# Second-layer FFN down-projection: half of the output columns moved to a token-major form, with a reworked final norm and store

A Trainium2 kernel in Tile, reviewed for correctness before it was run.

## The reference

~~~python
import math
import jax, jax.numpy as jnp
from jax import lax
import numpy as np
D_MODEL = 1024
BATCH = 1
SEQ = 256
DEPTH = 2
N_A_LAYERS = DEPTH // 2
N_B_LAYERS = DEPTH - N_A_LAYERS
POOL_WINDOWS = (2, 4, 8, 16)
N_POOL_GROUPS = len(POOL_WINDOWS)
POOL_GROUP = D_MODEL // N_POOL_GROUPS
HEAD_DIM = 64
N_HEADS = D_MODEL // HEAD_DIM
MOBA_BLOCK = 256
MOBA_TOPK = 3
Q_BLOCK = 128
NUM_BUCKETS = 32
MAX_DISTANCE = 128
D_FF = -(-8 * D_MODEL // (3 * 256)) * 256
EPS = 1e-6
kernel_name = 'yoco_pool_moba_hybrid'
def rmsnorm(x, g):
    xf = x.astype(jnp.float32)
    y = xf * lax.rsqrt(jnp.mean(xf * xf, axis=-1, keepdims=True) + EPS)
    return (y * g.astype(jnp.float32)).astype(x.dtype)
def pool_mixer(h, w, scale):
    B, T, D = h.shape
    hf = h.astype(jnp.float32)
    csum = jnp.concatenate([jnp.zeros((B, 1, D), jnp.float32), jnp.cumsum(hf, axis=1)], axis=1)
    t = jnp.arange(T)
    outs = []
    for g, win in enumerate(POOL_WINDOWS):
        sl = slice(g * POOL_GROUP, (g + 1) * POOL_GROUP)
        start = jnp.maximum(t + 1 - win, 0)
        cnt = (t + 1 - start).astype(jnp.float32)
        window_sum = csum[:, 1:, sl] - jnp.take(csum[:, :, sl], start, axis=1)
        outs.append(window_sum / cnt[None, :, None] - hf[:, :, sl])
    d = jnp.stack(outs, axis=2).astype(h.dtype)
    y = jnp.einsum('btgc,gce->btge', d, w).reshape(B, T, D)
    return y * scale
def swiglu(h, w_gate_up, w_down):
    gu = h @ w_gate_up
    gate, up = jnp.split(gu, 2, axis=-1)
    return (jax.nn.silu(gate) * up) @ w_down
def rel_bucket(n):
    max_exact = NUM_BUCKETS // 2
    nf = jnp.maximum(n, max_exact).astype(jnp.float32)
    large = max_exact + (jnp.log(nf / max_exact) / math.log(MAX_DISTANCE / max_exact)
                         * (NUM_BUCKETS - max_exact)).astype(jnp.int32)
    large = jnp.minimum(large, NUM_BUCKETS - 1)
    return jnp.where(n < max_exact, n, large)
def shared_kv(x, g, w_kv):
    B, T, D = x.shape
    h = rmsnorm(x, g)
    kv = h @ w_kv
    k, v = jnp.split(kv, 2, axis=-1)
    n_blocks = -(-T // MOBA_BLOCK)
    pad = n_blocks * MOBA_BLOCK - T
    def to_blocks(a):
        a = a.reshape(B, T, N_HEADS, HEAD_DIM).transpose(0, 2, 1, 3)
        a = jnp.pad(a, ((0, 0), (0, 0), (0, pad), (0, 0)))
        return a.reshape(B, N_HEADS, n_blocks, MOBA_BLOCK, HEAD_DIM)
    k_blocks = to_blocks(k)
    v_blocks = to_blocks(v)
    k_mean = jnp.mean(k_blocks.astype(jnp.float32), axis=3).astype(k_blocks.dtype)
    return k_blocks, v_blocks, k_mean
def moba_attention(q, k_blocks, v_blocks, k_mean, rel_bias):
    B, T = q.shape[0], q.shape[1]
    n_q = T // Q_BLOCK
    n_blocks = k_blocks.shape[2]
    topk = min(MOBA_TOPK, n_blocks)
    scale = HEAD_DIM ** -0.5
    h_idx = jnp.arange(N_HEADS)[:, None, None]
    bias_t = rel_bias.T.astype(jnp.float32)
    q_blocks = q.transpose(0, 2, 1, 3).reshape(B, N_HEADS, n_q, Q_BLOCK, HEAD_DIM)
    q_blocks = q_blocks.transpose(0, 2, 1, 3, 4).reshape(B * n_q, N_HEADS, Q_BLOCK, HEAD_DIM)
    b_idx = jnp.repeat(jnp.arange(B), n_q)
    qb_idx = jnp.tile(jnp.arange(n_q), B)
    j_blk = jnp.arange(MOBA_BLOCK)
    def step(args):
        qblk, b, qb = args
        kb = k_blocks[b]
        vb = v_blocks[b]
        km = k_mean[b]
        qs = qb * Q_BLOCK
        own = qs // MOBA_BLOCK
        qpos = qs + jnp.arange(Q_BLOCK)
        gate = jnp.einsum('hqd,hnd->hqn', qblk, km).astype(jnp.float32)
        gate = jnp.where(jnp.arange(n_blocks)[None, None, :] < own, gate, -jnp.inf)
        _, sel = lax.top_k(gate, topk)
        sel_valid = jnp.arange(topk) < jnp.minimum(own, topk)
        k_sel = kb[h_idx, sel]
        v_sel = vb[h_idx, sel]
        s_sel = jnp.einsum('hqd,hqkjd->hqkj', qblk, k_sel).astype(jnp.float32) * scale
        kpos_sel = sel[..., None] * MOBA_BLOCK + j_blk
        k_own = lax.dynamic_index_in_dim(kb, own, axis=1, keepdims=False)
        v_own = lax.dynamic_index_in_dim(vb, own, axis=1, keepdims=False)
        s_own = jnp.einsum('hqd,hjd->hqj', qblk, k_own).astype(jnp.float32) * scale
        kpos_own = own * MOBA_BLOCK + j_blk
        L_sel = topk * MOBA_BLOCK
        s = jnp.concatenate([s_sel.reshape(N_HEADS, Q_BLOCK, L_sel), s_own], axis=-1)
        kpos = jnp.concatenate([kpos_sel.reshape(N_HEADS, Q_BLOCK, L_sel),
                                jnp.broadcast_to(kpos_own[None, None, :], (N_HEADS, Q_BLOCK, MOBA_BLOCK))], axis=-1)
        valid_sel = jnp.broadcast_to(sel_valid[None, None, :, None], (N_HEADS, Q_BLOCK, topk, MOBA_BLOCK)).reshape(N_HEADS, Q_BLOCK, L_sel)
        valid_own = jnp.broadcast_to(kpos_own[None, None, :] <= qpos[None, :, None], (N_HEADS, Q_BLOCK, MOBA_BLOCK))
        valid = jnp.concatenate([valid_sel, valid_own], axis=-1)
        bucket = rel_bucket(jnp.maximum(qpos[None, :, None] - kpos, 0))
        bias = bias_t[h_idx, bucket]
        s = jnp.where(valid, s + bias, -jnp.inf)
        p = jax.nn.softmax(s, axis=-1).astype(vb.dtype)
        p_sel = p[..., :L_sel].reshape(N_HEADS, Q_BLOCK, topk, MOBA_BLOCK)
        p_own = p[..., L_sel:]
        return (jnp.einsum('hqkj,hqkjd->hqd', p_sel, v_sel)
                + jnp.einsum('hqj,hjd->hqd', p_own, v_own))
    o = lax.map(step, (q_blocks, b_idx, qb_idx))
    o = o.reshape(B, n_q, N_HEADS, Q_BLOCK, HEAD_DIM).transpose(0, 1, 3, 2, 4)
    return o.reshape(B, T, D_MODEL)
def setup_inputs(seed: int = 0) -> dict:
    key = jax.random.key(seed)
    ks = jax.random.split(key, 14)
    f32 = jnp.float32
    nrm = lambda k, shape: jax.random.normal(k, shape, f32)
    x = nrm(ks[0], (BATCH, SEQ, D_MODEL))
    norm_mixer = 1.0 + 0.05 * nrm(ks[1], (DEPTH, D_MODEL))
    norm_ffn = 1.0 + 0.05 * nrm(ks[2], (DEPTH, D_MODEL))
    pool_w = nrm(ks[3], (N_A_LAYERS, N_POOL_GROUPS, POOL_GROUP, POOL_GROUP)) * POOL_GROUP ** -0.5
    pool_scale = 1.0 + 0.05 * nrm(ks[4], (N_A_LAYERS, D_MODEL))
    kv_norm = 1.0 + 0.05 * nrm(ks[5], (D_MODEL,))
    w_kv = nrm(ks[6], (D_MODEL, 2 * D_MODEL)) * D_MODEL ** -0.5
    w_q = nrm(ks[7], (N_B_LAYERS, D_MODEL, D_MODEL)) * D_MODEL ** -0.5
    w_o = nrm(ks[8], (N_B_LAYERS, D_MODEL, D_MODEL)) * D_MODEL ** -0.5
    rel_bias = 0.5 * nrm(ks[9], (NUM_BUCKETS, N_HEADS))
    w_gate_up = nrm(ks[10], (DEPTH, D_MODEL, 2 * D_FF)) * D_MODEL ** -0.5
    w_down = nrm(ks[11], (DEPTH, D_FF, D_MODEL)) * D_FF ** -0.5
    final_norm = 1.0 + 0.05 * nrm(ks[12], (D_MODEL,))
    return {'x': x, 'norm_mixer': norm_mixer, 'norm_ffn': norm_ffn, 'pool_w': pool_w,
            'pool_scale': pool_scale, 'kv_norm': kv_norm, 'w_kv': w_kv, 'w_q': w_q, 'w_o': w_o,
            'rel_bias': rel_bias, 'w_gate_up': w_gate_up, 'w_down': w_down, 'final_norm': final_norm}
def reference(x, norm_mixer, norm_ffn, pool_w, pool_scale, kv_norm, w_kv, w_q, w_o,
              rel_bias, w_gate_up, w_down, final_norm):
    B, T, D = x.shape
    k_blocks = v_blocks = k_mean = None
    for layer in range(DEPTH):
        if layer < N_A_LAYERS:
            x = x + pool_mixer(rmsnorm(x, norm_mixer[layer]), pool_w[layer], pool_scale[layer])
        else:
            j = layer - N_A_LAYERS
            if j == 0:
                k_blocks, v_blocks, k_mean = shared_kv(x, kv_norm, w_kv)
            h = rmsnorm(x, norm_mixer[layer])
            q = (h @ w_q[j]).reshape(B, T, N_HEADS, HEAD_DIM)
            o = moba_attention(q, k_blocks, v_blocks, k_mean, rel_bias)
            x = x + o @ w_o[j]
        x = x + swiglu(rmsnorm(x, norm_ffn[layer]), w_gate_up[layer], w_down[layer])
    return rmsnorm(x, final_norm)
_drawn_inputs = setup_inputs
def setup_inputs(seed=0):
    import zlib
    import numpy as np
    out = dict(_drawn_inputs(seed))
    spreads = {}
    factors = {'kv_norm': 5.049}
    for name, (base, spread) in spreads.items():
        noise = np.random.default_rng([zlib.crc32(name.encode()), seed]).standard_normal(out[name].shape)
        drawn = base * np.exp(spread * noise) if base else spread * noise
        out[name] = __import__('jax').numpy.asarray(drawn.astype(out[name].dtype))
    for name, factor in factors.items():
        out[name] = (out[name] * factor).astype(out[name].dtype)
    return out
~~~

## The kernel before

This version passed the check below.

~~~python
from contextlib import ExitStack
import concourse.bass as bass
import concourse.tile as tile
from concourse import mybir
from concourse.masks import make_identity
from concourse._compat import with_exitstack
F32 = mybir.dt.float32
F32R = mybir.dt.float32r
AF = mybir.ActivationFunctionType
ALU = mybir.AluOpType
P = 128
T = 256
D = 1024
KT = D // P
DFF = 2816
FT = DFF // P
HEADS = 16
PAIRS = HEADS // 2
WINDOWS = (2, 4, 8, 16)
EPS = 1e-6
MASKED = -1.0e30
CH = 1024
RAWS, HALVES = 6, 5
LEAD = 3
URGENT = 100
BESIDE = (4, 0, 5, 0, 6, 0, 7)
WARM = 11
V_MIX0, V_MIX1, V_FFN0, V_FFN1, V_SCALE, V_KV, V_FINAL = range(7)
@with_exitstack
def yoco_kernel(ctx, tc, xT, vecs, pool_w, kq, wv, wo, rel_bias, gu, dn, band, onehot, mask, out):
    nc = tc.nc
    const = ctx.enter_context(tc.tile_pool(name="const", bufs=1))
    wpool = ctx.enter_context(tc.tile_pool(name="wpool", bufs=3))
    work = ctx.enter_context(tc.tile_pool(name="work", bufs=2))
    dram = ctx.enter_context(tc.tile_pool(name="dram", bufs=1, space=bass.MemoryType.DRAM))
    psum = ctx.enter_context(tc.tile_pool(name="psum", bufs=8, space=bass.MemoryType.PSUM))
    def bank():
        return psum.tile([P, 512], F32, name="bank", tag="bank")
    x = const.tile([P, KT, T], F32, name="x")
    vec = const.tile([P, 7, KT], F32, name="vec")
    def load(src, cols):
        raw = wpool.tile([P, CH], F32, name="raw", tag="raw", bufs=RAWS)
        nc.sync.dma_start(raw[:, :cols], src)
        return raw
    def split(raw, cols):
        hi = wpool.tile([P, CH], F32R, name="whi", tag="whi", bufs=HALVES)
        lo = wpool.tile([P, CH], F32R, name="wlo", tag="wlo", bufs=HALVES)
        nc.scalar.activation(hi[:, :cols], raw[:, :cols], AF.Copy)
        nc.vector.tensor_tensor(lo[:, :cols], raw[:, :cols], hi[:, :cols].bitcast(F32), op=ALU.subtract)
        return hi, lo
    def mm3(o, w, a, first, last):
        (wh, wl), (ah, al) = w, a
        nc.tensor.matmul(o, wh, ah, start=first, stop=False)
        nc.tensor.matmul(o, wh, al, start=False, stop=False)
        nc.tensor.matmul(o, wl, ah, start=False, stop=last)
    def mm2(o, w, a, first, last):
        wh, wl = w
        nc.tensor.matmul(o, wh, a.rearrange("p a t -> p (a t)"), start=first, stop=False)
        nc.tensor.matmul(o[:, :T], wl, a[:, 0, :], start=False, stop=last)
    def pieces(name, key, src):
        n = src.shape[-1]
        return [(name, (key, i), src[:, i * CH:min((i + 1) * CH, n)], min(CH, n - i * CH)) for i in range(-(-n // CH))]
    plan = []
    for name, count, src in (("gu0", FT, gu[0]), ("dn0", KT, dn[0]), ("wv", 2, wv), ("kq", PAIRS, kq), ("wo", KT, wo),
                             ("gu1", FT, gu[1]), ("dn1", KT, dn[1])):
        for key in range(count):
            plan += pieces(name, key, src[key])
    plan[:2 * LEAD] = sorted(plan[:2 * LEAD], key=lambda c: (2 * c[1][0] + 4 * c[1][1], c[1][0]))
    raws, ready = {}, {}
    at = {"load": 0, "split": 0}
    def fetch(n):
        while at["load"] < min(n, len(plan)):
            name, key, src, cols = plan[at["load"]]
            raws[at["load"]] = load(src, cols)
            at["load"] += 1
    def prepare(n):
        while at["split"] < min(n, len(plan)):
            i = at["split"]
            name, key, src, cols = plan[i]
            ready[name, key] = split(raws.pop(i), cols)
            at["split"] += 1
            fetch(at["split"] + RAWS)
    used = {"n": 0}
    def weights(name, key):
        i = used["n"]
        assert plan[i][:2] == (name, key), (plan[i][:2], name, key)
        used["n"] += 1
        prepare(i + HALVES)
        return ready.pop((name, key))
    big_f32 = const.tile([P, 2 * FT * T], F32, name="early", tag="big")
    pw, pwg, z, xsq = (big_f32[:, i * 2048:(i + 1) * 2048] for i in range(4))
    bands = big_f32[:, 8192:8192 + 4 * 272].rearrange("p (g c) -> p g c", g=4)
    for kind, g in ("x", 0), ("w", 0), ("x", 1), ("x", 2), ("w", 1), ("x", 3), ("w", 2), ("w", 3):
        if kind == "x":
            nc.sync.dma_start(x[:, 2 * g:2 * g + 2, :], xT[:, 2 * g:2 * g + 2, :])
            if g == 0:
                nc.sync.dma_start(vec, vecs)
        else:
            nc.sync.dma_start(pw[:, g * 512:(g + 1) * 512], pool_w[:, g * 512:(g + 1) * 512])
            if g == 2:
                nc.sync.dma_start(bands, band)
    fetch(RAWS)
    ones = const.tile([P, P], F32, name="ones")
    nc.vector.memset(ones, 1.0)
    mean1 = const.tile([P, 1], F32, name="mean1")
    nc.vector.memset(mean1, 1.0 / D)
    mhalf = const.tile([P, 2], F32, name="mhalf")
    nc.vector.memset(mhalf, -0.5)
    ident = const.tile([P, P], F32, name="ident")
    make_identity(nc, ident)
    warm = bank()
    for i in range(WARM):
        nc.tensor.matmul(warm[:, :P], ones, ones, start=True, stop=True)
    act = {s: const.tile([P, KT, 2, T], F32R, name=f"act{s}") for s in "ab"}
    act_hi, act_lo = ({s: act[s][:, :, i] for s in "ab"} for i in range(2))
    def rcol(mean, tag):
        v = work.tile([P, 2], F32, name="rv", tag="rv")
        nc.vector.tensor_scalar(v, mean, EPS, None, op0=ALU.add)
        r = const.tile([P, 2], F32, name=f"r_{tag}")
        nc.gpsimd.tensor_tensor(r, v, mhalf, op=ALU.pow)
        return r
    def stats_mean(acc):
        c = bank()
        for t in range(2):
            nc.tensor.matmul(c[:, t:t + 1], acc[:, t * P:(t + 1) * P], mean1, start=True, stop=True)
        return c[:, :2]
    def broadcast(r, tag):
        dg = work.tile([P, 2, P], F32, name="dg", tag="dg", bufs=1)
        for t in range(2):
            nc.vector.tensor_scalar(dg[:, t, :], ident, r[:, t:t + 1], None, op0=ALU.mult)
        c = bank()
        nc.tensor.matmul(c[:, :T], ones, dg.rearrange("p a b -> p (a b)"), start=True, stop=True)
        return c[:, :T]
    acc = {}
    def square(tag, m, eng=None):
        sq = work.tile([P, T], F32, name="sq", tag="sq")
        if m == 0:
            sq = acc[tag] = work.tile([P, T], F32, name="acc", tag="acc")
        nc.scalar.activation(sq, x[:, m, :], AF.Square)
        if m:
            (eng or nc.vector).tensor_tensor(acc[tag], acc[tag], sq, op=ALU.add)
    def split_x(m, v, s):
        g = vec[:, v, m:m + 1]
        nc.scalar.activation(act_hi[s][:, m, :], x[:, m, :], AF.Copy, scale=g)
        nc.vector.scalar_tensor_tensor(act_lo[s][:, m, :], x[:, m, :], g, act_hi[s][:, m, :].bitcast(F32),
                                       op0=ALU.mult, op1=ALU.subtract)
    def big():
        return const.tile([P, FT, 2, T], F32R, name="big", tag="big")
    za = [[bank() for _ in range(2)] for _ in range(2)]
    zs = z.rearrange("p (g t e) -> p g t e", g=4, t=2)
    def projected(g):
        for k in (2 * g, 2 * g + 1):
            s = slice(k * T, (k + 1) * T)
            nc.vector.tensor_scalar(pwg[:, s], pw[:, s], vec[:, V_MIX0, k:k + 1], None, op0=ALU.mult)
        for t in range(2):
            for k in (2 * g, 2 * g + 1):
                nc.tensor.matmul(za[g // 2][t][:, g % 2 * T:(g % 2 + 1) * T], x[:, k, t * P:(t + 1) * P], pwg[:, k * T:(k + 1) * T],
                                 start=(k % 2 == 0), stop=(k % 2 == 1))
    def scaled(g):
        for t in range(2):
            nc.scalar.activation(zs[:, g, t, :], za[g // 2][t][:, g % 2 * T:(g % 2 + 1) * T], AF.Copy, scale=r0[:, t:t + 1])
    projected(0)
    projected(1)
    for g in range(4):
        s = slice(g * 512, (g + 1) * 512)
        nc.scalar.activation(xsq[:, s], x[:, 2 * g:2 * g + 2, :].rearrange("p a b -> p (a b)"), AF.Square)
        if g:
            nc.vector.tensor_tensor(xsq[:, :512], xsq[:, :512], xsq[:, s], op=ALU.add)
    nc.vector.tensor_tensor(xsq[:, :T], xsq[:, :T], xsq[:, T:2 * T], op=ALU.add)
    r0 = rcol(stats_mean(xsq[:, :T]), "mix0")
    projected(2)
    scaled(0)
    scaled(1)
    def mixed(m):
        g, es = m // 2, slice(m % 2 * P, m % 2 * P + P)
        y = bank()
        nc.tensor.matmul(y[:, :P], zs[:, g, 0, es], bands[:, g, :P], start=True, stop=True)
        nc.tensor.matmul(y[:, P:T], zs[:, g, 1, es], bands[:, g, 144:272], start=True, stop=False)
        nc.tensor.matmul(y[:, P:P + 16], zs[:, g, 0, es], bands[:, g, P:144], start=False, stop=True)
        with tc.high_priority(URGENT):
            nc.vector.scalar_tensor_tensor(x[:, m, :], y[:, :T], vec[:, V_SCALE, m:m + 1], x[:, m, :], op0=ALU.mult, op1=ALU.add)
            split_x(m, V_FFN0, "b")
        square("ffn0", m, nc.gpsimd)
    def bias_table():
        rb = work.tile([P, 6 * P], F32, name="rb", tag="pr")[:32, :HEADS]
        oh = work.tile([P, 6 * P], F32, name="oh", tag="pr")[:32, :384]
        mk = work.tile([P, 6 * P], F32, name="mk", tag="sn")[:HEADS, :384]
        nc.gpsimd.dma_start(rb, rel_bias)
        nc.gpsimd.dma_start(oh, onehot)
        nc.gpsimd.dma_start(mk, mask)
        c = bank()
        nc.tensor.matmul(c[:HEADS, :384], rb, oh, start=True, stop=True)
        row = work.tile([P, 6 * P], F32, name="row", tag="sn")[:HEADS, :384]
        nc.vector.tensor_tensor(row, c[:HEADS, :384], mk, op=ALU.add)
        rows = dram.tile([HEADS, 16, 384], F32, name="rows")
        nc.gpsimd.dma_start(rows, row.unsqueeze(1).to_broadcast([HEADS, 16, 384]))
        return rows
    def spread(rows):
        table = const.tile([P, HEADS, T], F32, name="table", tag="table")
        src = rows[0:HEADS, 0:16, 0:384]
        for a in range(0, P, 16):
            nc.gpsimd.dma_start(table[a:a + 16], bass.AP(tensor=src.tensor, offset=src.offset + 127 - a,
                                                         ap=[[383, 16], [16 * 384, HEADS], [1, T]]))
        return table
    def ffn(l, s, tag, after, step=lambda n: None):
        hid = big()
        hh, hl = hid[:, :, 0], hid[:, :, 1]
        R = work.tile([P, T], F32, name="R", tag="R", bufs=1)
        def gated(j, a):
            t = work.tile([P, 2, T], F32, name="ev", tag="ev")
            sg = work.tile([P, T], F32, name="sg", tag="sg")
            for u in range(2):
                nc.scalar.activation(t[:, u, :], a[u][:, T:], AF.Copy)
                nc.vector.tensor_tensor(t[:, u, :], a[u][:, :T], t[:, u, :], op=ALU.add)
                nc.vector.tensor_tensor(t[:, u, :], t[:, u, :], R, op=ALU.mult)
            nc.scalar.activation(sg, t[:, 0, :], AF.Silu)
            h = work.tile([P, T], F32, name="h", tag="h")
            nc.vector.tensor_tensor(h, sg, t[:, 1, :], op=ALU.mult)
            nc.scalar.activation(hh[:, j, :], h, AF.Copy)
            nc.vector.tensor_tensor(hl[:, j, :], h, hh[:, j, :].bitcast(F32), op=ALU.subtract)
        order = [(j, k) for j in range(FT) for k in range(KT)]
        if l == 0:
            order.sort(key=lambda c: (c[1] + 2 * c[0], c[0]) if c[0] < LEAD else (99, *c))
        tiles, w = {}, {}
        stats = (0, KT - 1) if l == 0 else (1, 1)
        scale = (2, KT - 3) if l == 0 else (2, 0)
        done, r = [], None
        for n, (j, k) in enumerate(order):
            step(n)
            if k == 0:
                tiles[j] = [bank(), bank()]
            if k % 4 == 0:
                w[j] = weights(f"gu{l}", (j, k // 4))
            wh, wl = w[j]
            for u in range(2):
                c = slice(k % 4 * T + u * P, k % 4 * T + (u + 1) * P)
                mm2(tiles[j][u], (wh[:, c], wl[:, c]), act[s][:, k], k == 0, k == KT - 1)
            if (j, k) == stats:
                r = rcol(stats_mean(acc[tag]), tag)
            if (j, k) == scale:
                nc.scalar.activation(R, broadcast(r, tag), AF.Copy)
                r = R
            if k == KT - 1:
                done.append(j)
            while r is R and done:
                jj = done.pop(0)
                gated(jj, tiles.pop(jj))
        for m in range(KT):
            a = bank()
            for k in range(FT):
                if k % 8 == 0:
                    wh, wl = weights(f"dn{l}", (m, k // 8))
                c = slice(k % 8 * P, (k % 8 + 1) * P)
                if m == KT - 1 and l == 1:
                    mm3(a[:, :T], (wh[:, c], wl[:, c]), (hh[:, k, :], hl[:, k, :]), k == 0, k == FT - 1)
                else:
                    mm2(a, (wh[:, c], wl[:, c]), hid[:, k], k == 0, k == FT - 1)
            if not (m == KT - 1 and l == 1):
                nc.vector.tensor_tensor(x[:, m, :], a[:, T:], x[:, m, :], op=ALU.add)
            nc.vector.tensor_tensor(x[:, m, :], a[:, :T], x[:, m, :], op=ALU.add)
            after(m)
    def after0(m):
        split_x(m, V_KV, "a")
        split_x(m, V_MIX1, "b")
        square("mix1", m)
    state = {}
    def step0(n):
        if n == 0:
            mixed(0)
            mixed(1)
            prepare(2)
            projected(3)
            scaled(2)
            scaled(3)
            mixed(2)
            mixed(3)
        elif n <= len(BESIDE) and BESIDE[n - 1]:
            mixed(BESIDE[n - 1])
        elif n == 4 * KT:
            state["rows"] = bias_table()
        elif n == 8 * KT:
            state["table"] = spread(state["rows"])
    ffn(0, "b", "ffn0", after0, step0)
    table = state["table"]
    flat = big().rearrange("p a b c -> p (a b c)")
    vparts = [flat[:, i * 2048:(i + 1) * 2048].rearrange("p (t c) -> p t c", t=2) for i in range(2)]
    oparts = [flat[:, 4096 + i * 2048:4096 + (i + 1) * 2048].rearrange("p (q t) -> p q t", q=PAIRS) for i in range(2)]
    kparts = [[flat[:, 8192 + (2 * i + j) * 512:8192 + (2 * i + j + 1) * 512] for j in range(2)] for i in range(2)]
    for tl in kparts[0] + kparts[1]:
        nc.gpsimd.memset(tl[:64, T:].bitcast(F32), 0.0)
        nc.gpsimd.memset(tl[64:, :T].bitcast(F32), 0.0)
    va = [[bank(), bank()] for _ in range(2)]
    for h in range(2):
        for i in range(4):
            wh, wl = weights("wv", (h, i))
            if (h, i) == (0, 2):
                r1 = rcol(stats_mean(acc["mix1"]), "mix1")
            if (h, i) == (1, 0):
                rb = broadcast(r1, "mix1")
                R2 = work.tile([P, 2, T], F32, name="R2", tag="R2", bufs=1)
                nc.scalar.activation(R2[:, 0, :], rb, AF.Copy)
                nc.scalar.activation(R2[:, 1, :], rb, AF.Copy, scale=0.125)
            for kk in range(2):
                k = 2 * i + kk
                c = slice(kk * 512, (kk + 1) * 512)
                for t in range(2):
                    ts = slice(t * P, (t + 1) * P)
                    mm3(va[h][t], (act_hi["a"][:, k, ts], act_lo["a"][:, k, ts]), (wh[:, c], wl[:, c]), k == 0, k == KT - 1)
        for t in range(2):
            vh, vl = (v[:, t, h * 512:(h + 1) * 512] for v in vparts)
            nc.scalar.activation(vh, va[h][t], AF.Copy, scale=r1[:, t:t + 1])
            nc.vector.scalar_tensor_tensor(vl, va[h][t], r1[:, t:t + 1], vh.bitcast(F32), op0=ALU.mult, op1=ALU.subtract)
    kqs, probs, proj, kqw = {}, {}, {}, [None]
    def project(p, ks):
        if ks[0] == 0:
            proj[p] = [bank(), bank()]
        a = proj[p]
        for k in ks:
            if k % 4 == 0:
                kqw[0] = weights("kq", (p, k // 4))
            wh, wl = kqw[0]
            for u, s in enumerate("ab"):
                c = slice(k % 4 * T + u * P, k % 4 * T + (u + 1) * P)
                mm3(a[u][:, :T], (wh[:, c], wl[:, c]), (act_hi[s][:, k, :], act_lo[s][:, k, :]), k == 0, k == KT - 1)
        if ks[-1] != KT - 1:
            return
        t = work.tile([P, 2, T], F32, name="ev", tag="ev")
        q = [work.tile([P, T], F32R, name=f"q{s}", tag=f"q{s}") for s in "hl"]
        ks = kparts[p % 2]
        with tc.high_priority(URGENT):
            for u in (1, 0):
                nc.vector.tensor_tensor(t[:, u, :], a[u][:, :T], R2[:, u, :], op=ALU.mult)
            parts = [(q[0], q[1], t[:, 1, :])]
            for f, c in ((slice(0, 64), slice(0, T)), (slice(64, P), slice(T, 2 * T))):
                parts.append((ks[0][f, c], ks[1][f, c], t[f, 0, :]))
            for hi, lo, src in parts:
                nc.scalar.activation(hi, src, AF.Copy)
            for hi, lo, src in parts:
                nc.vector.tensor_tensor(lo, src, hi.bitcast(F32), op=ALU.subtract)
        kqs[p] = q, ks
    def scores(p):
        (qh, ql), (kh, kl) = kqs.pop(p)
        a = [bank(), bank()]
        kh0, kl0 = (v.rearrange("p (b k) -> p b k", b=2)[:, :, :P] for v in (kh, kl))
        mm3(a[0][:, :T], (qh[:, :P], ql[:, :P]), (kh0, kl0), True, True)
        mm3(a[1], (qh[:, P:], ql[:, P:]), (kh, kl), True, True)
        sn = work.tile([P, 2, 3 * P], F32, name="sn", tag="sn")
        pr = work.tile([P, 2, 3 * P], F32, name="pr", tag="pr")
        mx = work.tile([P, 2, 2], F32, name="mx", tag="mx")
        sm = work.tile([P, 2, 2], F32, name="sm", tag="sm")
        iv = work.tile([P, 2, 2], F32, name="iv", tag="iv")
        cols = (slice(0, P), slice(P, 3 * P))
        with tc.high_priority(URGENT):
            for b in range(2):
                h = 2 * p + b
                for t, (src, add) in enumerate(((a[0][:, b * P:(b + 1) * P], table[:, h, P:T]), (a[1][:, b * T:(b + 1) * T], table[:, h, :]))):
                    nc.vector.tensor_tensor_reduce(sn[:, b, cols[t]], src, add, -1.0, 3.0e38, ALU.add, ALU.min, mx[:, b, t:t + 1])
            for b in range(2):
                for t in range(2):
                    nc.scalar.activation(pr[:, b, cols[t]], sn[:, b, cols[t]], AF.Exp, bias=mx[:, b, t:t + 1], scale=-1.0,
                                         accum_out=sm[:, b, t:t + 1])
            nc.vector.reciprocal(iv, sm)
            for b in range(2):
                for t in range(2):
                    nc.gpsimd.tensor_scalar(pr[:, b, cols[t]], pr[:, b, cols[t]], iv[:, b, t:t + 1], 1.0, op0=ALU.mult, op1=ALU.mult)
        probs[p] = pr
    pts = {}
    def turn(p):
        pr = probs.pop(p)
        c = [bank(), bank()]
        ph, pl = (work.tile([P, 2, 3 * P], F32R, name=f"p{s}", tag=f"p{s}", bufs=1) for s in "hl")
        for b in range(2):
            for i in range(3):
                nc.tensor.transpose(c[b][:, i * P:(i + 1) * P], pr[:, b, i * P:(i + 1) * P], ident)
        with tc.high_priority(URGENT):
            for b in range(2):
                nc.scalar.activation(ph[:, b, :], c[b][:, :3 * P], AF.Copy)
                nc.vector.tensor_tensor(pl[:, b, :], c[b][:, :3 * P], ph[:, b, :].bitcast(F32), op=ALU.subtract)
        pts[p] = ph, pl
    def values(p):
        ph, pl = pts.pop(p)
        o = bank()
        ob = o.rearrange("p (b q) -> p b q", b=2)
        for t, ks, dst in ((0, slice(0, T), ob), (1, slice(T, 3 * P), ob[:, :, P:])):
            vh, vl = (v[:, t, p * P:(p + 1) * P] for v in vparts)
            mm3(dst, (vh, vl), (ph[:, :, ks], pl[:, :, ks]), t == 0, t == 1)
        with tc.high_priority(URGENT):
            fs = [slice(64 * b, 64 * b + 64) for b in range(2)]
            for b, f in enumerate(fs):
                nc.scalar.activation(oparts[0][f, p, :], ob[f, b, :], AF.Copy)
            for b, f in enumerate(fs):
                nc.vector.tensor_tensor(oparts[1][f, p, :], ob[f, b, :], oparts[0][f, p, :].bitcast(F32), op=ALU.subtract)
    wos, wo_out = {}, {}
    def attend(ms, ks):
        for k in ks:
            for m in ms:
                if m not in wos:
                    wos[m] = weights("wo", (m, 0))
                    wo_out[m] = bank()
                c = slice(k * P, (k + 1) * P)
                mm3(wo_out[m][:, :T], (wos[m][0][:, c], wos[m][1][:, c]), (oparts[0][:, k, :], oparts[1][:, k, :]),
                    k == 0, k == PAIRS - 1)
                if k == PAIRS - 1:
                    with tc.high_priority(URGENT):
                        nc.vector.tensor_tensor(x[:, m, :], wo_out[m][:, :T], x[:, m, :], op=ALU.add)
                        split_x(m, V_FFN1, "a")
                    square("ffn1", m)
    for p in range(PAIRS):
        cut = 4 if p > 2 else 6
        project(p, range(cut))
        if p >= 3:
            values(p - 3)
        if p >= 1:
            scores(p - 1)
        if p >= 2:
            turn(p - 2)
        project(p, range(cut, KT))
    attend((0,), range(5))
    values(PAIRS - 3)
    turn(PAIRS - 2)
    scores(PAIRS - 1)
    attend((0,), (5,))
    attend((1,), range(6))
    values(PAIRS - 2)
    attend((2,), range(6))
    turn(PAIRS - 1)
    attend((3,), range(6))
    values(PAIRS - 1)
    attend((0, 1, 2, 3), (6,))
    attend((0, 1, 2, 3), (7,))
    for m in range(4, KT):
        attend((m,), range(KT))
    last = const.tile([P, 2, KT, T], F32, name="last", tag="table")
    xg, yt = last[:, 0], last[:, 1].rearrange("p k t -> p (k t)").rearrange("p (t c) -> p t c", t=2)
    def after1(m):
        if m < KT - 1:
            square("final", m)
        else:
            acc["last"] = work.tile([P, T], F32, name="sq", tag="sq")
            nc.scalar.activation(acc["last"], x[:, m, :], AF.Square)
        nc.vector.tensor_scalar(xg[:, m, :], x[:, m, :], vec[:, V_FINAL, m:m + 1], None, op0=ALU.mult)
    ffn(1, "a", "ffn1", after1)
    y = [[bank(), bank()] for _ in range(2)]
    cs = [bank(), bank()]
    def turned(ms):
        for m in ms:
            for t in range(2):
                nc.tensor.transpose(y[t][m // 4][:, m % 4 * P:m % 4 * P + P], xg[:, m, t * P:(t + 1) * P], ident)
    def sums(part, first):
        for t in range(2):
            nc.tensor.matmul(cs[t][:, :1], acc[part][:, t * P:(t + 1) * P], mean1, start=first, stop=not first)
    turned(range(3))
    sums("final", True)
    sums("last", False)
    turned(range(3, KT))
    v = work.tile([P, 2], F32, name="rv", tag="rv")
    r = work.tile([P, 2], F32, name="rlast")
    for t in range(2):
        nc.vector.tensor_scalar(v[:, t:t + 1], cs[t][:, :1], EPS, None, op0=ALU.add)
    nc.gpsimd.tensor_tensor(r, v, mhalf, op=ALU.pow)
    for i in range(4):
        s = slice(i * T, (i + 1) * T)
        nc.scalar.activation(yt[:, 0, s], y[0][i // 2][:, i % 2 * T:(i % 2 + 1) * T], AF.Copy, scale=r[:, 0:1])
        nc.vector.tensor_scalar(yt[:, 1, s], y[1][i // 2][:, i % 2 * T:(i % 2 + 1) * T], r[:, 1:2], None, op0=ALU.mult)
        for t in range(2):
            if i == 0:
                nc.sync.dma_start(out[:, t, s], yt[:, t, s])
            elif i > 1:
                a = slice((1, 3)[i - 2] * T, (3, 4)[i - 2] * T)
                nc.sync.dma_start(out[:, t, a], yt[:, t, a])
def _bucket(n):
    import numpy as np
    nf = np.maximum(n, 16).astype(np.float32)
    large = 16 + (np.log(nf / np.float32(16)) / np.float32(np.log(128 / 16)) * np.float32(16)).astype(np.int32)
    return np.where(n < 16, n, np.minimum(large, 31))
def _constants():
    import numpy as np
    t = np.arange(T)
    band = np.zeros((P, 4, 272), np.float32)
    for g, w in enumerate(WINDOWS):
        cnt = np.minimum(t + 1, w).astype(np.float32)
        full = ((t[None] >= t[:, None]) & (t[None] - t[:, None] < w)).astype(np.float32) / cnt
        full[t, t] -= 1
        band[:, g, :144], band[:, g, 144:] = full[:P, :144], full[P:, P:]
    n = 255 - np.arange(384)
    onehot = np.zeros((32, 384), np.float32)
    ok = n >= 0
    onehot[_bucket(np.maximum(n, 0))[ok], np.arange(384)[ok]] = 1
    mask = np.where(ok, 0, MASKED).astype(np.float32)[None].repeat(HEADS, 0)
    return band, onehot, np.ascontiguousarray(mask)
def kernel(**inputs):
    import numpy as np
    import concourse.bacc as bacc
    from concourse.bass_utils import run_bass_kernel_spmd
    i = {k: np.asarray(v) for k, v in inputs.items()}
    def feat(v):
        return v.reshape(KT, P).T
    xT = i["x"][0].T.reshape(KT, P, T).transpose(1, 0, 2)
    vecs = np.stack([feat(v) for v in (i["norm_mixer"][0], i["norm_mixer"][1], i["norm_ffn"][0], i["norm_ffn"][1],
                                       i["pool_scale"][0], i["kv_norm"], i["final_norm"])], axis=1)
    pool_w = i["pool_w"][0].reshape(4, 2, P, T).transpose(2, 0, 1, 3).reshape(P, 2 * D)
    wk, wvv = i["w_kv"][:, :D], i["w_kv"][:, D:]
    kq = np.stack([wk.reshape(KT, P, PAIRS, P), i["w_q"][0].reshape(KT, P, PAIRS, P)], axis=3)
    kq = kq.transpose(2, 1, 0, 3, 4).reshape(PAIRS, P, 2 * D)
    wv = wvv.reshape(KT, P, 2, 512).transpose(2, 1, 0, 3).reshape(2, P, 4 * D)
    wo = i["w_o"][0].reshape(PAIRS, P, KT, P).transpose(2, 1, 0, 3).reshape(KT, P, D)
    gu = i["w_gate_up"].reshape(2, KT, P, 2, FT, P).transpose(0, 4, 2, 1, 3, 5).reshape(2, FT, P, 2 * D)
    dn = i["w_down"].reshape(2, FT, P, KT, P).transpose(0, 3, 2, 1, 4).reshape(2, KT, P, FT * P)
    band, onehot, mask = _constants()
    arrays = {"xT": xT, "vecs": vecs, "pool_w": pool_w, "kq": kq, "wv": wv, "wo": wo, "rel_bias": i["rel_bias"],
              "gu": gu, "dn": dn, "band": band, "onehot": onehot, "mask": mask}
    arrays = {f"in_{k}": np.ascontiguousarray(v) for k, v in arrays.items()}
    nc = bacc.Bacc("TRN2", target_bir_lowering=False, num_devices=1)
    args = [nc.dram_tensor(k, a.shape, mybir.dt.from_np(a.dtype), kind="ExternalInput").ap() for k, a in arrays.items()]
    args.append(nc.dram_tensor("out_0", (P, 2, D), F32, kind="ExternalOutput").ap())
    with tile.TileContext(nc) as tc, tc.manual_schedule(engines={mybir.EngineType.PE}):
        yoco_kernel(tc, *args)
    r = run_bass_kernel_spmd(nc, [arrays], core_ids=[0])
    y = r.results[0]["out_0"]
    return np.ascontiguousarray(y.transpose(1, 0, 2).reshape(1, T, D))
~~~

## The change

The last down-projection used to produce all eight feature chunks feature-major and transpose them all at the end. Now only the first four chunks go that way. The other 512 columns are accumulated token-major in two PSUM banks, seeded with the residual through an identity matmul, so their scale, norm and store need no transpose. The final RMS statistic joins a column-sum for the first half with a ScalarE square-accumulate for the second, and the first token tile finishes while TensorE still works on the second.

~~~diff
--- before.py
+++ after.py
@@ -24,11 +24,12 @@
 LEAD = 3
 URGENT = 100
 BESIDE = (4, 0, 5, 0, 6, 0, 7)
 WARM = 11
+LAST = 4
 V_MIX0, V_MIX1, V_FFN0, V_FFN1, V_SCALE, V_KV, V_FINAL = range(7)
 @with_exitstack
-def yoco_kernel(ctx, tc, xT, vecs, pool_w, kq, wv, wo, rel_bias, gu, dn, band, onehot, mask, out):
+def yoco_kernel(ctx, tc, xT, vecs, pool_w, kq, wv, wo, rel_bias, gu, dn, dt, gfin, band, onehot, mask, out):
     nc = tc.nc
     const = ctx.enter_context(tc.tile_pool(name="const", bufs=1))
     wpool = ctx.enter_context(tc.tile_pool(name="wpool", bufs=3))
     work = ctx.enter_context(tc.tile_pool(name="work", bufs=2))
@@ -61,9 +62,9 @@
         n = src.shape[-1]
         return [(name, (key, i), src[:, i * CH:min((i + 1) * CH, n)], min(CH, n - i * CH)) for i in range(-(-n // CH))]
     plan = []
     for name, count, src in (("gu0", FT, gu[0]), ("dn0", KT, dn[0]), ("wv", 2, wv), ("kq", PAIRS, kq), ("wo", KT, wo),
-                             ("gu1", FT, gu[1]), ("dn1", KT, dn[1])):
+                             ("gu1", FT, gu[1]), ("dn1", LAST, dn[1]), ("dt", FT // 2, dt)):
         for key in range(count):
             plan += pieces(name, key, src[key])
     plan[:2 * LEAD] = sorted(plan[:2 * LEAD], key=lambda c: (2 * c[1][0] + 4 * c[1][1], c[1][0]))
     raws, ready = {}, {}
@@ -244,22 +245,23 @@
                 done.append(j)
             while r is R and done:
                 jj = done.pop(0)
                 gated(jj, tiles.pop(jj))
+        if l:
+            return hid
         for m in range(KT):
-            a = bank()
-            for k in range(FT):
-                if k % 8 == 0:
-                    wh, wl = weights(f"dn{l}", (m, k // 8))
-                c = slice(k % 8 * P, (k % 8 + 1) * P)
-                if m == KT - 1 and l == 1:
-                    mm3(a[:, :T], (wh[:, c], wl[:, c]), (hh[:, k, :], hl[:, k, :]), k == 0, k == FT - 1)
-                else:
-                    mm2(a, (wh[:, c], wl[:, c]), hid[:, k], k == 0, k == FT - 1)
-            if not (m == KT - 1 and l == 1):
-                nc.vector.tensor_tensor(x[:, m, :], a[:, T:], x[:, m, :], op=ALU.add)
-            nc.vector.tensor_tensor(x[:, m, :], a[:, :T], x[:, m, :], op=ALU.add)
-            after(m)
+            down(l, hid, m, after)
+        return hid
+    def down(l, hid, m, after):
+        a = bank()
+        for k in range(FT):
+            if k % 8 == 0:
+                wh, wl = weights(f"dn{l}", (m, k // 8))
+            c = slice(k % 8 * P, (k % 8 + 1) * P)
+            mm2(a, (wh[:, c], wl[:, c]), hid[:, k], k == 0, k == FT - 1)
+        nc.vector.tensor_tensor(x[:, m, :], a[:, T:], x[:, m, :], op=ALU.add)
+        nc.vector.tensor_tensor(x[:, m, :], a[:, :T], x[:, m, :], op=ALU.add)
+        after(m)
     def after0(m):
         split_x(m, V_KV, "a")
         split_x(m, V_MIX1, "b")
         square("mix1", m)
@@ -429,46 +431,64 @@
     attend((0, 1, 2, 3), (6,))
     attend((0, 1, 2, 3), (7,))
     for m in range(4, KT):
         attend((m,), range(KT))
-    last = const.tile([P, 2, KT, T], F32, name="last", tag="table")
-    xg, yt = last[:, 0], last[:, 1].rearrange("p k t -> p (k t)").rearrange("p (t c) -> p t c", t=2)
+    last = const.tile([P, 4096], F32, name="last", tag="table")
+    xg = last[:, :LAST * T].rearrange("p (k t) -> p k t", k=LAST)
+    yu = last[:, 1024:3072].rearrange("p (t c) -> p t c", t=2)
+    gf, junk = last[:, 3072:3584], last[:, 3584:]
+    nc.sync.dma_start(gf, bass.AP(tensor=gfin.tensor, offset=gfin.offset, ap=[[0, P], [1, 512]]))
     def after1(m):
-        if m < KT - 1:
-            square("final", m)
-        else:
-            acc["last"] = work.tile([P, T], F32, name="sq", tag="sq")
-            nc.scalar.activation(acc["last"], x[:, m, :], AF.Square)
+        square("final", m)
         nc.vector.tensor_scalar(xg[:, m, :], x[:, m, :], vec[:, V_FINAL, m:m + 1], None, op0=ALU.mult)
-    ffn(1, "a", "ffn1", after1)
-    y = [[bank(), bank()] for _ in range(2)]
-    cs = [bank(), bank()]
-    def turned(ms):
-        for m in ms:
+    hid = ffn(1, "a", "ffn1", after1)
+    for m in range(LAST):
+        down(1, hid, m, after1)
+    acc1 = [bank(), bank()]
+    for t in range(2):
+        for m in range(LAST, KT):
+            nc.tensor.matmul(acc1[t][:, (m - LAST) * P:(m - LAST + 1) * P], x[:, m, t * P:(t + 1) * P], ident,
+                             start=(m == LAST), stop=False, skip_group_check=True)
+    def product(w, ks, t):
+        for k in ks:
+            c, ts = slice(k % 2 * 512, k % 2 * 512 + 512), slice(t * P, (t + 1) * P)
+            (wh, wl), (ah, al) = w, (hid[:, k, 0, ts], hid[:, k, 1, ts])
+            for i, (lhs, rhs) in enumerate(((ah, wh), (ah, wl), (al, wh))):
+                nc.tensor.matmul(acc1[t], lhs, rhs[:, c], start=False, stop=(k == FT - 1 and i == 2), skip_group_check=True)
+    ce = work.tile([P, 2], F32, name="rv", tag="rv")
+    sq2 = work.tile([P, 2], F32, name="sq2")
+    v = work.tile([P, 2], F32, name="v2")
+    r = work.tile([P, 2], F32, name="rlast")
+    def finish(t):
+        nc.scalar.activation(junk, acc1[t], AF.Square, scale=1.0 / 32, accum_out=sq2[:, t:t + 1])
+        nc.vector.tensor_tensor(yu[:, t, 512:], acc1[t], gf, op=ALU.mult)
+        nc.vector.tensor_tensor(v[:, t:t + 1], sq2[:, t:t + 1], ce[:, t:t + 1], op=ALU.add)
+        nc.gpsimd.tensor_tensor(r[:, t:t + 1], v[:, t:t + 1], mhalf[:, :1], op=ALU.pow)
+        cut = 640
+        nc.scalar.activation(yu[:, t, cut:], yu[:, t, cut:], AF.Copy, scale=r[:, t:t + 1])
+        nc.vector.tensor_scalar(yu[:, t, :cut], yu[:, t, :cut], r[:, t:t + 1], None, op0=ALU.mult)
+        nc.sync.dma_start(out[:, t, :cut], yu[:, t, :cut])
+        nc.scalar.dma_start(out[:, t, cut:], yu[:, t, cut:])
+    ws = {}
+    for i in range(FT // 2 - 2):
+        w = weights("dt", (i, 0))
+        for k in (2 * i, 2 * i + 1):
             for t in range(2):
-                nc.tensor.transpose(y[t][m // 4][:, m % 4 * P:m % 4 * P + P], xg[:, m, t * P:(t + 1) * P], ident)
-    def sums(part, first):
-        for t in range(2):
-            nc.tensor.matmul(cs[t][:, :1], acc[part][:, t * P:(t + 1) * P], mean1, start=first, stop=not first)
-    turned(range(3))
-    sums("final", True)
-    sums("last", False)
-    turned(range(3, KT))
-    v = work.tile([P, 2], F32, name="rv", tag="rv")
-    r = work.tile([P, 2], F32, name="rlast")
+                product(w, (k,), t)
+        if i == 1:
+            c = stats_mean(acc["final"])
+            nc.vector.tensor_scalar(ce, c, EPS, None, op0=ALU.add)
+            for t in range(2):
+                y = bank()
+                for m in range(LAST):
+                    nc.tensor.transpose(y[:, m * P:(m + 1) * P], xg[:, m, t * P:(t + 1) * P], ident)
+                nc.scalar.activation(yu[:, t, :512], y, AF.Copy)
+    ws = [weights("dt", (i, 0)) for i in range(FT // 2 - 2, FT // 2)]
     for t in range(2):
-        nc.vector.tensor_scalar(v[:, t:t + 1], cs[t][:, :1], EPS, None, op0=ALU.add)
-    nc.gpsimd.tensor_tensor(r, v, mhalf, op=ALU.pow)
-    for i in range(4):
-        s = slice(i * T, (i + 1) * T)
-        nc.scalar.activation(yt[:, 0, s], y[0][i // 2][:, i % 2 * T:(i % 2 + 1) * T], AF.Copy, scale=r[:, 0:1])
-        nc.vector.tensor_scalar(yt[:, 1, s], y[1][i // 2][:, i % 2 * T:(i % 2 + 1) * T], r[:, 1:2], None, op0=ALU.mult)
-        for t in range(2):
-            if i == 0:
-                nc.sync.dma_start(out[:, t, s], yt[:, t, s])
-            elif i > 1:
-                a = slice((1, 3)[i - 2] * T, (3, 4)[i - 2] * T)
-                nc.sync.dma_start(out[:, t, a], yt[:, t, a])
+        for i, w in enumerate(ws):
+            k = FT - 4 + 2 * i
+            product(w, (k, k + 1), t)
+        finish(t)
 def _bucket(n):
     import numpy as np
     nf = np.maximum(n, 16).astype(np.float32)
     large = 16 + (np.log(nf / np.float32(16)) / np.float32(np.log(128 / 16)) * np.float32(16)).astype(np.int32)
@@ -505,11 +525,13 @@
     wv = wvv.reshape(KT, P, 2, 512).transpose(2, 1, 0, 3).reshape(2, P, 4 * D)
     wo = i["w_o"][0].reshape(PAIRS, P, KT, P).transpose(2, 1, 0, 3).reshape(KT, P, D)
     gu = i["w_gate_up"].reshape(2, KT, P, 2, FT, P).transpose(0, 4, 2, 1, 3, 5).reshape(2, FT, P, 2 * D)
     dn = i["w_down"].reshape(2, FT, P, KT, P).transpose(0, 3, 2, 1, 4).reshape(2, KT, P, FT * P)
+    dt = i["w_down"][1][:, LAST * P:].reshape(FT // 2, 2, P, 512).transpose(0, 2, 1, 3).reshape(FT // 2, P, 1024)
+    gfin = i["final_norm"][LAST * P:].reshape(1, 512)
     band, onehot, mask = _constants()
     arrays = {"xT": xT, "vecs": vecs, "pool_w": pool_w, "kq": kq, "wv": wv, "wo": wo, "rel_bias": i["rel_bias"],
-              "gu": gu, "dn": dn, "band": band, "onehot": onehot, "mask": mask}
+              "gu": gu, "dn": dn, "dt": dt, "gfin": gfin, "band": band, "onehot": onehot, "mask": mask}
     arrays = {f"in_{k}": np.ascontiguousarray(v) for k, v in arrays.items()}
     nc = bacc.Bacc("TRN2", target_bir_lowering=False, num_devices=1)
     args = [nc.dram_tensor(k, a.shape, mybir.dt.from_np(a.dtype), kind="ExternalInput").ap() for k, a in arrays.items()]
     args.append(nc.dram_tensor("out_0", (P, 2, D), F32, kind="ExternalOutput").ap())
~~~

## The check

The check is the build for the chip, then a run in the instruction-level simulator with its race detector on. The run must end, and the outputs must be finite and agree with the reference within bounds. The ways it can end:

A. it passes
B. a data race: two accesses to the same memory (SBUF, PSUM or DRAM) that nothing orders, a PSUM bank conflict among them
C. a semaphore race: a wait that different increments can meet, or an increment or clear that is not ordered with a wait and can change what the wait sees
D. deadlock or hang: instructions wait on each other for ever, whether the build finds the cycle, the simulator stops, or the run times out
E. NaN or inf turns up in an output or on the way
F. wrong values: finite, but they differ from the reference by more than the check allows
G. a read of memory that was never written or still holds another tile's data, or an access out of bounds
H. the build refuses the kernel: no space, an operand or instruction that the hardware rules do not allow, or a check of the builder such as low-precision accumulation
I. the chip stops the program with an error

## The review, before the run

**PSUM accumulation in `acc1` (highest risk).** Each `acc1[t]` is one full bank. Four fp32 identity matmuls seed columns 0–511 with `x[:, m]` for m = 4..7, and only m = 4 carries `start=(m == LAST)`. The Trainium skill's PSUM page says that a first matmul clears the written-bits of the whole 2 KiB bank in the quadrants it writes. Chunks 5–7 therefore find clear bits and overwrite, and every later `product` finds set bits and adds. The two groups sit in different banks, so neither clears the other's bits. `skip_group_check=True` covers the unusual grouping. `stop` is raised once per t, at k = 21, i = 2, over all 512 columns.

**K coverage.** `range(FT // 2 - 2)` is 9 trips, k = 0..17 for both t. The tail uses `k = FT - 4 + 2 * i`, giving 18, 19 and 20, 21. All 22 chunks are covered once. The three products hh, hl and lh match the precision of `mm2`.

**Weight layout.** `dt` reshapes rows to (11, 2, 128, 512) and moves the partition forward, so chunk k sits at columns `k % 2 * 512`, as `product` slices it. `hid[:, k, 0, ts]` is [128, 128] F32R and the moving side is 512 F32R columns, the same shapes as the `wv` step.

**Plan order and slots.** After gu1 come 4 × 3 dn1 pieces and then 11 dt pieces of 1024. `down` asks for (m, 0..2), then dt 0..8, then 9 and 10, so the assert holds. Piece q prepares up to q+4, which takes the slot of q−1, already consumed in PE order. Holding dt 9 and 10 together needs two of five slots, with nothing left to split.

**Banks.** At most `acc1` (2), the `stats_mean` bank, two `y` banks and a draining `down` bank are live, under 8. First writes follow creation order.

**Tile `last`.** It has 4096 columns like `table`: xg 0–1023, yu 1024–3071, gf 3072–3583, junk 3584–4095, all disjoint. Its first write is the `gf` DMA, which must wait for the readers of `table`. Those are all in `scores`, traced earlier, so no cycle forms with the weight loads on the same queue.

**`gf` source.** `[[0, P], [1, 512]]` stays inside the (1, 512) tensor.

**Norm arithmetic.** `acc["final"]` now sums chunks 0–3, and `mean1` gives sum/1024; `ce` adds EPS. Square with scale 1/32 gives x²/1024, summed into `sq2`. `v` is therefore the full mean plus EPS, and pow −0.5 follows. `accum_out` into a fresh column matches the existing Exp use.

**Output.** Columns 0–511 of `yu` hold transposed x·g and 512–1023 hold `acc1 * gf`. Both are scaled by r in the ranges :640 and 640:. DVE's range crosses ACT's earlier copy, a tracked dependency. The two stores touch disjoint columns of `out`.

**SBUF space.** Tiles total about 208,250 bytes per partition before padding, against about 212,800 usable. `sq2` and `v2` add four tiny slots, which fits even at 128 bytes each.

**Layer 0.** `down` keeps the old `mm2` path and both adds, and it is defined before the first `ffn` call. Kernel arguments match the order of `arrays`.

**Uninitialised reads.** `ce`, both columns of `sq2`, `v`, `r` and all of `yu` are written before use. `junk` is never read.

**Least trusted place.** In `finish`, ScalarE's Square and VectorE's multiply both read the whole of `acc1[t]` with no data dependency between them. On the chip, reads of one bank and quadrant by two engines collide. Tile is stated to serialise any same-bank pair of two engines within a tensor, and two reads are not a data race in the ordinary sense. TensorE is then writing the other bank. This closes the suspicion, though less firmly than the others.

A 86%, B 5%, C 1%, D 2%, E 1%, F 2%, G 1%, H 2%, I 0%.

Forecast: A

## The result

The version passed the check. It also gave the right result on a Trainium2 chip.

## Which parts matter

Each of these was run through the same check:

- the change without its part at lines 65 to 65 (from `("gu1", FT, gu[1]), ("dn1", KT, dn[1])):`) of the kernel before: was refused by the build ("AssertionError: (('dn1', (4, 0)), 'dt', (0, 0)) /   line 539, in kernel: yoco_kernel(tc, *args) /   line 473, in yoco_kernel: w = weights("dt", (i, 0))")

## Why

The riskiest place is the shared accumulator `acc1[t]`. Four identity matmuls write the residual into column chunks 0–127 up to 384–511 of one bank, and `start=(m == LAST)` is true for the first alone. By the Trainium skill's page "PSUM — Partial Sum Buffer", that start clears the written-bits of the whole 2 KiB bank in the quadrants written. Chunks 5–7 then overwrite on clear bits and set them, so every `product` matmul with `start=False` adds to the seed over all 512 columns.

Two small slips would have broken this. With a start on every `m`, each seed would clear the bits of the chunks before it, and the first product would overwrite the residual of chunks 4–6. With no start at all, data left by the bank's earlier user would be added in wherever its written-bits were still set. Neither slip was run.

The two token halves sit in separate banks, so neither start touches the other half.

The contraction is complete. The loop `for i in range(FT // 2 - 2)` covers k = 0..17 for both halves, and `k = FT - 4 + 2 * i` gives 18, 19 and 20, 21 for each half. Each k gets the three products hi·hi, hi·lo and lo·hi, the same set that `mm2` forms.

The weight order is the one part tested alone. Without the changed plan line the build refused with `AssertionError: (('dn1', (4, 0)), 'dt', (0, 0))`. The plan still held eight `dn1` chunks and no `dt`, while the new code asks for `dt` after `LAST` chunks. With the line, the plan supplies four chunks of three pieces and then eleven `dt` pieces, which is the order of the `weights` calls. The assert checks names, keys and order. It cannot see a wrong host layout. The reshape of `dt` to (11, 2, 128, 512) with the partition moved forward has to agree with `c = slice(k % 2 * 512, k % 2 * 512 + 512)`, and it does.

Holding the last two pieces at once is safe. `prepare(i + HALVES)` has split every piece by the time `dt` 6 is taken, so no later split wants the slot of a held piece.

The norm is divided over two paths that must share a scale. `stats_mean(acc["final"])` gives the sum of squares over the first 512 features divided by 1024. `AF.Square, scale=1.0 / 32` gives x²/1024, summed into `sq2`. EPS enters once, in `ce`. A scale of 1/1024 in the Square would have shrunk the second half's share a further 1024 times; that was not run.

The tile `last` takes the slot of `table`, and both have 4096 columns. Its first write is the DMA into `gf`. In code order the readers of `table` are in `scores`, before that DMA, and the weight loads that those readers need are traced earlier still. The DMA can wait for them without a cycle. Within `last` the regions 0–1023, 1024–3071, 3072–3583 and 3584–4095 are disjoint.

In `finish`, the Square and the multiply by `gf` both read `acc1[t]` on different engines. Neither needs the other's data, and what keeps them apart is Tile's rule that same-bank accesses of two engines within a tensor are serialised. Meanwhile TensorE may be writing `acc1[1]`, another bank, while half 0 finishes. The in-place scalings split at column 640. VectorE's part reads the copy that ScalarE made and the first 128 columns of VectorE's own product, and ScalarE's part reads the rest of that product; both are tracked dependencies.

The pass and the correct chip run cover the version as a whole, on the inputs run. The evidence does not separate the seed, the norm scaling or the bank serialisation by runs of their own, and no timing is shown.

## On a chip

Two engines reading one PSUM bank and quadrant at once raise an error on the chip even when both only read, according to the Trainium skill's page "PSUM — Partial Sum Buffer", and the two readers in `finish` depend on Tile's serialisation to avoid it. The chip run gave the right result, so no harm from such a collision showed in the run made. The check counts a PSUM bank conflict among its data races; whether that covers a pair of reads is not shown.

## The review in hindsight

The forecast was right. The deciding step was the written-bit trace: "only m = 4 carries `start=(m == LAST)`", followed by what chunks 5–7 and the products find in the bank. The plan count, "4 × 3 dn1 pieces and then 11 dt pieces of 1024", is the point that the left-out run confirms: with the old plan line the assert stops the build at exactly that junction.

The norm check also did real work by matching `mean1` against the 1/32 in the Square. The review named the two readers of `acc1[t]` as the least trusted place, closed them by the same-bank serialisation, and said that this closure was the less firm one. That weighting fits what is shown. No step is contradicted by the result.

## What to carry to other kernels

When a PSUM bank is seeded by matmuls in column chunks and then accumulated over its full width, check that in each quadrant written exactly one matmul of the group, the first one issued there, carries the start flag, because the flag clears the bits of the whole bank in the quadrants written. When a weight stream follows a fixed plan, change the plan together with its consumers; an assert on name and key turns a mismatch of name, key or order into a build refusal, as the left-out run shows. When two engines drain one bank, look for what keeps them apart even if both only read.
